# A change to a kernel

A Trainium2 kernel in Tile. Each change is traced through the code before it is run; then its result is given, and at the end why.

## The inputs

From the reference program:

~~~python
D_MODEL = 1024
BATCH = 1
SEQ = 512
DEPTH = 2
ATT_HEADS = 8
ATT_HEAD_DIM = 64
ATT_WIDTH = ATT_HEADS * ATT_HEAD_DIM
DILATED_PATTERNS = ((128, 1), (512, 4), (2048, 16))
ATT_BLOCK = 128
ROPE_THETA = 500000.0
ROPE_DIM = ATT_HEAD_DIM // 4
MLSTM_HEADS = 4
MLSTM_HEAD_DIM = 128
MLSTM_WIDTH = MLSTM_HEADS * MLSTM_HEAD_DIM
MLSTM_CHUNK = 64
CONV_WIDTH = 4
FORGET_BIAS = 3.0
D_FF = 4 * D_MODEL
NORM_EPS = 1e-6
COL_AQ = 0
COL_AK = COL_AQ + ATT_WIDTH
COL_AV = COL_AK + ATT_WIDTH
COL_MQ = COL_AV + ATT_WIDTH
COL_MK = COL_MQ + MLSTM_WIDTH
COL_MV = COL_MK + MLSTM_WIDTH
COL_MO = COL_MV + MLSTM_WIDTH
COL_MI = COL_MO + MLSTM_WIDTH
COL_MF = COL_MI + MLSTM_HEADS
COL_GA = COL_MF + MLSTM_HEADS
COL_GB = COL_GA + D_MODEL
D_IN = COL_GB + D_MODEL
GRID_W = 64
CTX_LEN = 256
N_MIXERS = 4
Q_BLOCK = 128
ROPE_BASE = 10000.0
EPS = 1e-6
F32 = jnp.float32
MLA_HEADS = 16
MLA_Q_RANK = 384
MLA_KV_RANK = 256
MLA_NOPE = 64
MLA_ROPE = 32
MLA_V = 64
MLA_WIDTH = MLA_HEADS * MLA_V
def setup_inputs(seed=0):
    out = dict(first_inputs(seed))
    for name, value in second_inputs(seed + 1).items():
        if name != "x":
            out[name + "_2"] = value
    return out
def setup_inputs(seed=0):
    import zlib
    import numpy as np
    out = dict(_drawn_inputs(seed))
    spreads = {}
    factors = {'conv_b': 5.617,
     'mlstm_norm_w': 2.667,
     'ada_b_2': 2.739,
     'mla_q_norm_2': 8.0,
     'mla_w_uq_2': 3.212,
     'mla_kv_norm_2': 8.0,
     'gla_b_gf_2': 6.236,
     'gla_b_gb_2': 7.545,
     'gla_o_norm_2': 5.84}
    for name, (base, spread) in spreads.items():
        noise = np.random.default_rng([zlib.crc32(name.encode()), seed]).standard_normal(out[name].shape)
        drawn = base * np.exp(spread * noise) if base else spread * noise
        out[name] = __import__('jax').numpy.asarray(drawn.astype(out[name].dtype))
    for name, factor in factors.items():
        out[name] = (out[name] * factor).astype(out[name].dtype)
    return out
~~~

## The kernel

This version passes the check below. Parts that the changes do not touch are left out, as marked.

~~~python
import itertools
import math
from contextlib import ExitStack
import numpy as np
import concourse.bass as bass
import concourse.tile as tile
from concourse import mybir
F32 = mybir.dt.float32
F32R = mybir.dt.float32r
I32 = mybir.dt.int32
U32 = mybir.dt.uint32
AF = mybir.ActivationFunctionType
OP = mybir.AluOpType
# ... lines 14 to 25 left out
def _wide(w, k0, c0, n=512):
    return w[k0 * 128:(k0 + 2) * 128, c0:c0 + n].reshape(2, 128, n).transpose(1, 0, 2).reshape(128, 2 * n)
def _cols(v):
    return v.reshape(-1, 128).T
def pack_layer(a, l):
    w = a["w_in"][l]
    u = [_wide(w, k, c) for c in (C_AQ, C_AK, C_AV, C_MV) for k in (0, 2, 4, 6)]
    for h in range(4):
        u += [_tall(w, c + 128 * h) for c in (C_MQ, C_MK, C_MO)]
    pa, pb, wo = a["w_proj_att"][l], a["w_proj_mlstm"][l], a["w_out"][l]
    for kh in range(2):
        for j in range(4 * kh, 4 * kh + 4):
            u += [_tall(w, C_GA + 128 * j), _tall(w, C_GB + 128 * j),
                  np.concatenate([_tall(pa, 128 * j), _tall(pb, 128 * j)], axis=1)]
        for ch in range(2):
            u += [_wide(wo, 4 * kh + k, 512 * ch) for k in (0, 2)]
    f1, f2 = a["w_ff1"][l], a["w_ff2"][l]
    for b in range(9):
        if b < 8:
            u += [_tall(f1, 512 * b + 128 * j) for j in range(4)]
        if b:
            for ch in range(2):
                u += [_wide(f2, 4 * (b - 1) + k, 512 * ch) for k in (0, 2)]
# ... lines 49 to 56 left out
def pack_mla(a):
    w, uq, ukv, wo = (a[f"mla_{n}_2"][0] for n in ("w_in", "w_uq", "w_ukv", "w_out"))
    u = [_wide(w, 2 * k, 0, 384) for k in range(4)] + [_wide(w, 2 * k, 384, 288) for k in range(4)]
# ... lines 60 to 62 left out
    q = uq.reshape(384, 16, 96)
    swap = q[:, :, 64:96].reshape(384, 16, 2, 2, 8)[:, :, :, ::-1].reshape(384, 16, 32)
    q = np.concatenate([q, swap], axis=2).reshape(384, 2048)
    for p in range(8):
        if p % 4 == 0:
            u.append(np.concatenate([_tall(kn, 128 * (p + j)) for j in range(4)], axis=1))
# ... lines 69 to 75 stand in the diff
    k, q = ([_tall(w, c + 128 * h) for h in range(4)] for c in (512, 0))
    v, gate, o = ([[_wide(m, 2 * i, c + 512 * b) for i in range(4)] for b in range(2)]
                  for m, c in ((w, 1024), (w, 2048), (wo, 0)))
    u = [_tall(np.tile(w[:, 3072:3104], (1, 4)), 0)] + k + q[0:2] + v[0] + [q[2]] + v[1] + [q[3]]
    return _units(u + gate[0] + gate[1] + o[0] + o[1])
def _units(u):
    m = np.zeros((len(u), 128, 1024), np.float32)
    for i, x in enumerate(u):
# ... lines 84 to 90 left out
def constants():
    i = np.arange(128)
    c = {"ident": np.eye(128, dtype=np.float32)}
# ... lines 94 to 97 left out
    inv = np.float32(500000.0) ** (-np.arange(0, 16, 2, dtype=np.float32) / np.float32(16))
    n = np.arange(512, dtype=np.int32)
    iv = np.float32(10000.0) ** (-np.arange(8, dtype=np.float32) / np.float32(8))
# ... lines 101 to 106 left out
    c["spread"] = np.zeros((8, 2, 128), np.float32)
    for h in range(4):
        c["spread"][h, 0, 32 * h] = c["spread"][4 + h, 1, 32 * h] = 1.0
# ... lines 110 to 143 left out
class Prog:
    def __init__(self, tc, A, ctx):
        self.tc, self.nc, self.A, self.ctx = tc, tc.nc, A, ctx
        self.const = self.pool("const", 1)
        self.res = self.pool("res", 1)
        self.raw = self.pool("raw", 2)
        self.spl = self.pool("spl", 4)
        self.sm = self.pool("sm", 4)
        self.mhalf = self.const.tile([128, 4], F32, name="mhalf")
        self.nc.gpsimd.memset(self.mhalf, -0.5)
        self.zero = self.const.tile([128, 1], F32, name="zero")
        self.nc.gpsimd.memset(self.zero, 0.0)
        self.ident = self.load(self.const, "k_ident", [128, 128], "ident")
    def pool(self, name, bufs, stack=None, **kw):
        return (stack or self.ctx).enter_context(self.tc.tile_pool(name=name, bufs=bufs, reuse_waits="tile", **kw))
    def load(self, pool, key, shape, name, dtype=F32, ap=None, **kw):
        t = pool.tile(shape, dtype, name=name, **kw)
        self.nc.sync.dma_start(t, self.A[key] if ap is None else ap)
        return t
    def rows(self, pool, ap, n, name, **kw):
        t = pool.tile([128, n], F32, name=name, **kw)
        self.nc.sync.dma_start(t, bass.AP(tensor=ap.tensor, offset=ap.offset, ap=[[0, 128], [1, n]]))
        return t
    def psum(self, st, **banks):
        self.ps = {k: (self.pool("ps" + k, n, st, space=PSUM), 512 * b) for k, (n, b) in banks.items()}
    def bank(self, k):
# ... lines 170 to 181 left out
    def split(self, hi, lo, src, scale=None):
# ... lines 183 to 195 left out
            raw = self.raw.tile([128, 1024], F32, name="raw")
            self.nc.sync.dma_start(raw[:, 0:n], units[i][:, 0:n])
            w = self.spl.tile([128, 2, 1024], F32R, name="spl")
# ... lines 199 to 204 left out
        mm(ps, lh, rh, start=start, stop=False)
        mm(ps, lh, rl, start=False, stop=False)
        mm(ps, ll, rh, start=False, stop=stop)
# ... lines 208 to 215 left out
    def norm_T(self, xs, wbc, pool, tag, dst, t):
        nc = self.nc
        xn = pool.tile([128, 1024], F32, name="xn", tag=tag)
        ssq = self.sm.tile([128, 1], F32, name="ssq")
        nc.scalar.activation(xn, xs[t], AF.Square, accum_out=ssq)
        r = self.rstd(ssq, D)
        nc.vector.scalar_tensor_tensor(xn, xs[t], r, wbc, op0=OP.mult, op1=OP.mult)
        for g in range(2):
            ps = self.bankT()
            for k in range(4):
                nc.tensor.transpose(ps[:, k * 128:(k + 1) * 128], xn[:, (4 * g + k) * 128:(4 * g + k + 1) * 128], self.ident)
            self.split(dst[g][:, 0, :, t * 128:(t + 1) * 128], dst[g][:, 1, :, t * 128:(t + 1) * 128],
                       ps.rearrange("p (k n) -> p k n", k=4))
def rms(P, dst, x, row, junk):
    ssq = P.sm.tile([128, 1], F32, name="ssq")
    P.nc.scalar.activation(junk, x, AF.Square, accum_out=ssq)
    r = P.rstd(ssq, D)
    P.nc.vector.scalar_tensor_tensor(dst, x, r, row, op0=OP.mult, op1=OP.mult)
def act_of(tiles):
    return lambda k: (tiles[k // 4][:, 0, k % 4], tiles[k // 4][:, 1, k % 4])
def trig_tables(P, ck):
    nc = P.nc
    pos = P.load(ck, "pos", [128, 4], "pos", I32)
    inv = P.load(ck, "k_inv", [128, 8], "inv")
    posf = ck.tile([128, 4], F32, name="posf")
    nc.vector.tensor_copy(posf, pos)
    ang = ck.tile([128, 2, 4, 8], F32, name="ang")
# ... lines 243 to 245 left out
    p1, p2 = 6.28125, 0.0019340515136718750
    p3 = 2.0 * math.pi - p1 - p2
    rn = ck.tile([128, 2, 4, 8], F32, name="rn")
    magic = 12582912.0
    nc.vector.tensor_scalar(rn[:, 0], ang[:, 0], 1.0 / (2.0 * math.pi), magic, op0=OP.mult, op1=OP.add)
    nc.vector.tensor_scalar(rn[:, 1], ang[:, 1], 1.0 / (2.0 * math.pi), 0.25, op0=OP.mult, op1=OP.add)
    nc.vector.tensor_scalar(rn[:, 1], rn[:, 1], magic, None, op0=OP.add)
    nc.vector.tensor_scalar(rn, rn, magic, None, op0=OP.subtract)
    for p in (p1, p2, p3):
        nc.vector.scalar_tensor_tensor(ang, rn, -p, ang, op0=OP.mult, op1=OP.add)
    nc.vector.tensor_scalar(ang[:, 1], ang[:, 1], math.pi / 2, None, op0=OP.add)
    nc.vector.tensor_scalar(ang, ang, 3.1415925, -3.1415925, op0=OP.min, op1=OP.max)
# ... lines 258 to 268 stand in the diff
    pp = P.pool("pp", 3, st)
    ck = P.pool("ck1", 1, st)
    dil = P.load(ck, "k_dil", [128, 512], "dil")
    anti = P.load(ck, "k_anti", [128, 128], "anti")
    for l in range(2):
        W = P.stream(f"wl{l}")
        if l == 0:
            norm = Norm(P, xs, A["norm_mix_w"][0], one, tmp, big)
            for t in range(4):
                norm(t)
        act = act_of(norm.dst)
        cl = P.load(tmp, f"cl{l}", [128, 73], "cl")
        b_qk, cw, cb = cl[:, 0:8], cl[:, 8:40], cl[:, 40:48]
        hb = tmp.tile([128, 24], F32, name="hb")
        nc.vector.tensor_scalar(hb, cl[:, 48:72], 0.5, None, op0=OP.mult)
        hb_mo, hb_ga, hb_gb, h_nw = hb[:, 0:4], hb[:, 4:12], hb[:, 12:20], hb[:, 20:24]
        def wide_z(c, evac):
            b = P.rows(one, A["b_in"][l][c:c + 512], 512, "bias")
            us = [W() for _ in range(4)]
            for t in range(4):
                ps = P.bankA()
                wide_acc(P, ps, us, act, t, 8)
                evac(t, ps, b)
        def tall(ps, w, a, ks, n0=0, n1=512, off=0):
            u = w.rearrange("p s (k n) -> p s k n", n=128)
            for i, k in enumerate(ks):
# ... lines 295 to 301 stand in the diff
            if l == 0 and i == 0:
                sin_b, cos_b = trig_tables(P, ck)
            if i < 2:
                z = dst.rearrange("p t (h d) -> p t h d", d=64)
                t1, t2 = z[:, :, :, 0:8], z[:, :, :, 8:16]
                ro = one.tile([128, 4, 4, 8, 8], F32, name="ro", tag="q4")
# ... lines 308 to 312 left out
                nc.vector.tensor_tensor(t2, ro[:, 2], ro[:, 3], op=OP.add)
        graw = one.tile([128, 64], F32, name="graw")
        nc.sync.dma_start(graw, A[f"wg{l}"])
        gw = one.tile([128, 2, 8, 8], F32R, name="gw")
        P.split(gw[:, 0], gw[:, 1], graw.rearrange("p (k n) -> p k n", n=8))
        psg = P.bankA()
        for k in range(8):
            hi, lo = act(k)
            P.mm3(psg[0:8], gw[:, 0, k], gw[:, 1, k], hi, lo, k == 0, k == 7)
        spread8 = P.load(one, "k_spread", [8, 2, 128], "spread8", tag="som")
        gz = one.tile([8, 512], F32, name="gz", tag="Mr")
        nc.scalar.activation(gz, psg[0:8], AF.Identity, bias=cl[0:8, 72:73])
        psr = [P.bankT() for _ in range(2)]
        for a in range(2):
            nc.tensor.matmul(psr[a], spread8[:, a], gz, start=True, stop=True)
        sp = one.tile([128, 512], F32, name="sp", tag="Mb")
        nc.scalar.activation(sp, psr[1], AF.Abs)
        nc.scalar.activation(sp, sp, AF.Exp, scale=-1.0)
        nc.scalar.activation(sp, sp, AF.Ln, bias=1.0)
        nc.vector.scalar_tensor_tensor(sp, psr[1], 0.0, sp, op0=OP.min, op1=OP.subtract)
        ar = one.tile([128, 2, 512], F32, name="ar", tag="q4")
        zb = P.zero.to_broadcast([128, 512])
        nc.vector.tensor_tensor_scan(ar[:, 1], sp, zb, 0.0, op0=OP.add, op1=OP.add)
        nc.vector.tensor_tensor(ar[:, 0], psr[0], ar[:, 1], op=OP.subtract)
        Mr = one.tile([128, 512], F32, name="Mr", tag="Mr")
        nc.vector.tensor_tensor_scan(Mr, ar[:, 0], zb, 0.0, op0=OP.max, op1=OP.max)
        nc.vector.scalar_tensor_tensor(ar[:, 1], ar[:, 1], -1.0, Mr, op0=OP.mult, op1=OP.subtract)
        psc = [P.bankT() for _ in range(2)]
# ... lines 341 to 344 left out
        aT = one.tile([128, 4, 4], F32, name="aT")
        nc.vector.tensor_copy(aT, pcv[0][:, :, :, 0])
        eT = one.tile([128, 4, 4], F32, name="eT")
        nc.scalar.activation(eT, pcv[1][:, :, :, 0], AF.Exp)
        mv = vp.tile([128, 4, 4, 129], F32, name="mv", tag="mv")
        nc.gpsimd.memset(mv[:, :, :, 128], 1.0)
        def put_mv(t, ps, b):
# ... lines 352 to 359 stand in the diff
            for hh in range(2):
                hs = slice(64 * hh, 64 * hh + 64)
                q = slice(t * 128, (t + 1) * 128)
                pss = P.bankS()
                P.mm3(pss[:, 0:w], qT[hs, 0, q], qT[hs, 1, q], kT[hs, 0, 0:w], kT[hs, 1, 0:w], True, True)
                p = pp.tile([128, 512], F32, name="p")
                mx = P.sm.tile([128, 1], F32, name="mx")
                nc.vector.tensor_tensor_reduce(p[:, 0:n], pss[:, 0:n], dil[:, 512 - n:512], 1.0, NEG, OP.add, OP.max, mx)
                nc.vector.tensor_scalar(mx, mx, -1.0, None, op0=OP.mult)
                sl = P.sm.tile([128, 1], F32, name="sl")
# ... lines 370 to 374 left out
        def weigh(hp, t, ps):
# ... lines 376 to 379 left out
            for p in ps:
# ... lines 381 to 383 left out
                pts.append(tmp.tile([128, 512], F32, name="pt"))
                nc.scalar.activation(pts[-1][:, 0:n], psp[:, 0:n], AF.Copy)
            for k in range(t + 1):
                for hh in range(2):
                    h = 2 * hp + hh
                    nc.tensor.matmul(weigh.o[64 * hh:64 * hh + 64, t * 128:(t + 1) * 128], av[:, k, h * 64:(h + 1) * 64],
                                     pts[hh][:, k * 128:(k + 1) * 128], start=(k == 0), stop=(k == t))
            if t == 3:
                P.split(yaT[:, 0, hp], yaT[:, 1, hp], weigh.o)
        def attention():
            before = None
            for hp in range(4):
                parts = []
                for i, (name, tag, scale) in enumerate((("qT", "q4", 0.125), ("kT", "k4", None))):
# ... lines 398 to 402 left out
                for t in range(4):
# ... lines 404 to 406 left out
                    before = now
# ... lines 408 to 410 left out
        def mlstm():
            for h in range(4):
# ... lines 413 to 444 left out
                def scores(t):
                    pss = P.bankS()
                    dt = tmp.tile([128, 4, 128], F32, name="dt")
                    for s in range(t + 1):
                        nc.tensor.matmul(pss[:, s * 128:(s + 1) * 128], mk[:, s * 128:(s + 1) * 128],
                                         mq[:, t * 128:(t + 1) * 128], start=True, stop=True)
                        nc.scalar.activation(dt[:, s], Md[:, t] if s == t else Mb[:, t * 128:(t + 1) * 128], AF.Exp,
                                             scale=-1.0, bias=aT[:, s, h:h + 1])
# ... lines 453 to 456 left out
                def values(t, dt):
# ... lines 458 to 460 left out
                    for s in range(t + 1):
                        nc.tensor.matmul(ps[:, t % 2, 0:129], dt[:, s], mv[:, s, h], start=(s == 0), stop=(s == t))
                    if t % 2 == 0:
                        return
                    rd = P.sm.tile([128, 2], F32, name="rd")
# ... lines 466 to 468 left out
                    ssq = P.sm.tile([128, 2], F32, name="ssq4")
                    for i in range(2):
                        nc.scalar.activation(hn[:, t2 + i], ps[:, i, 0:128], AF.Square, scale=rd[:, i:i + 1],
# ... lines 472 to 483 left out
                for t in range(4):
                    nc.tensor.transpose(pst[:, t * 128:(t + 1) * 128], hn[:, t], P.ident)
                y = tmp.tile([128, 512], F32, name="yf", tag="yf")
                nc.vector.tensor_tensor(y, pst, som, op=OP.mult)
                P.split(ybT[:, 0, h], ybT[:, 1, h], y)
# ... lines 489 to 495 stand in the diff
                    ps = P.bankA()
                    tall(ps, W(), act, range(8))
                    g = (tmp if j % 2 else pp).tile([128, 512], F32, name="tg", tag="pt" if j % 2 else "p")
                    nc.scalar.activation(g, ps, AF.Tanh, scale=0.5, bias=b[:, j:j + 1])
                    tg.append(g)
                w = W()
                mm = []
                for i, a in enumerate((ya, yb)):
                    ps = P.bankA()
                    tall(ps, w, a, range(4), off=4 * i)
                    nc.vector.scalar_tensor_tensor(tg[i], tg[i], 1.0, ps, op0=OP.add, op1=OP.mult)
                nc.vector.tensor_tensor(tg[0], tg[0], tg[1], op=OP.add)
                P.split(mx_T[:, 0, j % 4], mx_T[:, 1, j % 4], tg[0])
# ... lines 509 to 524 stand in the diff
                        ps = P.bankA()
                        tall(ps, ws[j] if ws else W(), act2, range(8), n0, n1)
                        r = tmp.tile([128, 512], F32, name="r", tag="yf")[:, n0:n1]
# ... lines 528 to 551 stand in the diff
def add_wide(P, W, a, xs, scale, done=None):
    us = {}
    order = [(ch, t) for ch in range(2) for t in range(4)]
    for ch, t in sorted(order, key=lambda p: p[::-1]) if done else order:
        if ch not in us:
            us[ch] = [W() for _ in range(2)]
        ps = P.bankA()
        wide_acc(P, ps, us[ch], a, t, 4)
        xv = xs[t][:, ch * 512:(ch + 1) * 512]
        P.nc.vector.scalar_tensor_tensor(xv, ps, scale, xv, op0=OP.mult, op1=OP.add)
        if done and ch:
            done(t)
def alternate(*parts):
    parts = list(parts)
    while parts:
        parts = [p for p in parts if next(p, parts) is not parts]
def wide_acc(P, ps, us, a, t, nk):
    for k in range(nk):
        hi, lo = a(k)
        u = us[k // 2].rearrange("p s (k n) -> p s k n", k=2)
        P.mm3(ps, hi[:, t * 128:(t + 1) * 128], lo[:, t * 128:(t + 1) * 128],
              u[:, 0, k % 2], u[:, 1, k % 2], k == 0, k == nk - 1)
class Modulation:
    def __init__(self, P):
        nc, A = P.nc, P.A
        self.P = P
        sb = P.const
        cv = P.load(sb, "cvec", [128, 8, 2], "cvec")
        self.cond = sb.tile([128, 8, 32], F32, name="cond")
        nc.gpsimd.memset(self.cond, 0.0)
        th = sb.tile([128, 8, 2], F32, name="cth")
        nc.scalar.activation(th, cv, AF.Tanh, scale=0.5)
        nc.vector.scalar_tensor_tensor(th, th, 1.0, cv, op0=OP.add, op1=OP.mult)
        nc.vector.tensor_scalar(self.cond[:, :, 0:2], th, 0.5, None, op0=OP.mult)
        self.sel = P.load(sb, "k_sel2", [128, 2], "sel2")
        self.ab = P.load(sb, "ada_b", [128, 2, 24], "ada_b")
        self.w = [None, None]
        self.m = [sb.tile([128, 24, 2], F32, name=f"mod{i}") for i in range(2)]
    def fetch(self, i, g, pool):
        w = pool.tile([128, 4, 512], F32, name="ada", tag=("mv", "av")[g % 2])
        self.P.nc.scalar.dma_start(w.rearrange("p k n -> p (k n)"), self.P.A[f"ada{i}"][g])
        self.w[g % 2] = w
    def use(self, i, g, pool, tag):
        P, nc = self.P, self.P.nc
        n, half = g // 2, g % 2
        if half == 0:
            self.ps = P.bankO()
        w = self.w[g % 2]
        for q in range(4):
            nc.tensor.matmul(self.ps[32 * q:32 * q + 32], self.cond[:, 4 * half + q], w[:, q],
                             start=(half == 0), stop=(half == 1))
        if half == 0:
            return
        m = pool.tile([128, 512], F32, name="mrow", tag=tag)
        nc.scalar.activation(m, self.ps, AF.Copy)
        pt = P.bankT()
        for j in range(4):
            nc.tensor.matmul(pt[:, 2 * j:2 * j + 2], m[:, j * 128:(j + 1) * 128], self.sel, start=True, stop=True)
        nc.vector.tensor_tensor(self.m[i][:, 4 * n:4 * n + 4], pt[:, 0:8].rearrange("p (j c) -> p j c", c=2),
                                self.ab[:, i, 4 * n:4 * n + 4, None].to_broadcast([128, 4, 2]), op=OP.add)
def spread(P, dst, cols):
    nc = P.nc
    for g in range(2):
        ps = P.bankT()
# ... lines 616 to 631 stand in the diff
        for g in range(2):
            ps = P.bankT()
            for k in range(4):
                nc.tensor.transpose(ps[:, k * 128:(k + 1) * 128], xn[:, (4 * g + k) * 128:(4 * g + k + 1) * 128], P.ident)
            for k in range(4 * g, 4 * g + 4):
                hi, lo = (v[:, o] for v in self.all(k, t > 3))
                v, b = ps[:, k % 4 * 128:(k % 4 + 1) * 128], shift[:, k:k + 1]
                nc.scalar.activation(hi, v, AF.Identity, bias=b)
                nc.vector.scalar_tensor_tensor(lo, v, b, f32(hi), op0=OP.add, op1=OP.subtract)
    def all(self, k, ctx):
        v = self.c[:, :, k] if ctx else self.x[k // 4][:, :, k % 4]
        return v[:, 0], v[:, 1]
    def still(self, t, k):
        return tuple(v[:, t % 4 * 128:(t % 4 + 1) * 128] for v in self.all(k, t > 3))
def wide(P, us, still, nk, n, tiles, evac, bank=None):
    later = None
    for t in tiles:
        ps = (bank or P.bankA)()
        for k in range(nk):
            hi, lo = still(t, k)
            u = us[k // 2][:, :, 0:2 * n].rearrange("p s (k n) -> p s k n", n=n)
            P.mm3(ps[:, 0:n], hi, lo, u[:, 0, k % 2], u[:, 1, k % 2], k == 0, k == nk - 1)
        if later:
            later()
# ... lines 656 to 667 stand in the diff
    spread(P, g, col)
def rotate(P, pool, v, tab):
    nc = P.nc
    z = v.rearrange("p (a b c) -> p a b c", a=2, b=2)
    x1, x2 = z[:, :, 0], z[:, :, 1]
    ro = pool.tile([128, 4, 2, 8], F32, name="ro")
    for i, (x, f) in enumerate(((x1, 0), (x2, 1), (x2, 0), (x1, 1))):
        nc.vector.tensor_tensor(ro[:, i], x, tab[:, f], op=OP.mult)
    nc.vector.tensor_tensor(x1, ro[:, 0], ro[:, 1], op=OP.subtract)
# ... lines 677 to 692 stand in the diff
    with ExitStack() as s1:
        P.psum(s1, A=(4, 1), T=(2, 1))
# ... lines 695 to 711 stand in the diff
                ssq = P.sm.tile([128, 1], F32, name="ssq")
                nc.scalar.activation(z[:, 0:n], ps[:, 0:n], AF.Square, accum_out=ssq)
                r = P.rstd(ssq, n)
                nc.vector.scalar_tensor_tensor(z[:, 0:n], ps[:, 0:n], r, row, op0=OP.mult, op1=OP.mult)
                if n == 256:
                    v = kr[:, 64 + 32 * t:96 + 32 * t]
                    nc.vector.tensor_copy(v, ps[:, 256:288])
                    if t < 4:
                        rotate(P, tmp, v, rope[:, t])
                def later():
                    pt = P.bankT()
                    for k in range(n // 128):
                        nc.tensor.transpose(pt[:, k * 128:(k + 1) * 128], z[:, k * 128:(k + 1) * 128], P.ident)
                    o = slice(t * 128, (t + 1) * 128)
                    P.split(dst[:, 0, :, o], dst[:, 1, :, o], pt[:, 0:n].rearrange("p (k n) -> p k n", n=128))
                return later
            return evac
        us = [W(768) for _ in range(4)]
        wide(P, us, H.still, 8, 384, TILES, low_rank(384, qn_row, cqT))
        us = [W(576) for _ in range(4)]
        wide(P, us, H.still, 8, 288, TILES, low_rank(256, kn_row, ckT))
        for j in range(8):
            w = W().rearrange("p s (k n) -> p s k n", k=8)
            for c, o, n in PARTS:
                ps = P.bankA()[:, 0:n]
                for k in range(8):
                    P.mm3(ps, w[:, 0, k], w[:, 1, k], *H.all(k, c), k == 0, k == 7)
# ... lines 739 to 751 stand in the diff
            return next(banks)()
        for c, o, n in PARTS:
            pt = P.bankT()
            for t in range(n // 128):
                c0 = 32 * (o // 128 + t)
                nc.tensor.transpose(pt[0:96, t * 128:(t + 1) * 128], kr[:, c0:c0 + 96], P.ident)
            for kT in kTs:
                P.split(kT[64:96, 0, o:o + n], kT[64:96, 1, o:o + n], pt[64:96, 0:n])
        def prepare(hp, bank=P.bankT):
            if hp % 4 == 0:
                prepare.kw = W().rearrange("p s (j k n) -> p s j k n", j=4, k=2)
            kw, qw = prepare.kw, W(768)[:, :, 0:768].rearrange("p s (i k n) -> p s i k n", i=2, k=3)
            qTs[hp] = [qp.tile([96, 2, 768], F32R, name="qT") for _ in range(2)]
            for c, o, n in PARTS:
                ps = bank()[:, 0:n]
                for k in range(2):
                    P.mm3(ps[:, 0:n], kw[:, 0, hp % 4, k], kw[:, 1, hp % 4, k],
                          ckT[:, 0, k, o:o + n], ckT[:, 1, k, o:o + n], k == 0, k == 1)
                for i in range(2):
                    kT = kTs[(2 * hp + i) % 4]
                    P.split(kT[0:64, 0, o:o + n], kT[0:64, 1, o:o + n], ps[64 * i:64 * i + 64, 0:n])
                yield
            for i in range(2):
                for c, o, n in PARTS:
                    ps = bank()[:, 0:n]
# ... lines 777 to 779 left out
                    if not c:
                        nc.vector.tensor_tensor(tab[0:32], ps[96:128], tab[96:128], op=OP.mult)
                        nc.vector.tensor_tensor(ps[64:96], ps[64:96], tab[64:96], op=OP.mult)
                        nc.vector.tensor_tensor(ps[64:96], ps[64:96], tab[0:32], op=OP.add)
                    qT = qTs[hp][i]
                    P.split(qT[:, 0, o:o + n], qT[:, 1, o:o + n], ps[0:96, 0:n], scale=96 ** -0.5)
                    yield
        qTs = {}
        alternate(prepare(0, bank))
        for b in range(2):
            us = [W()]
# ... lines 791 to 794 left out
        def softmax(hp, c, t0):
            two, m, c0 = (2, 256, 512) if c else (1, 768, 0)
            ps = []
            for i in range(2):
                qT, kT = qTs[hp][i], kTs[(2 * hp + i) % 4]
# ... lines 800 to 819 left out
        def weigh(hp, c, t0, ps):
# ... lines 821 to 824 left out
            for p in ps:
                pt = kp.tile([128, 768], F32, name="pt")
# ... lines 827 to 833 left out
            for t in range(two):
                for k in range(m // 128):
                    for i in range(2):
                        h = 2 * hp + i
                        nc.tensor.matmul(weigh.o[64 * i:64 * i + 64, (t0 + t) * 128:(t0 + t + 1) * 128],
                                         V[4 * c + k][:, h * 64:(h + 1) * 64],
# ... lines 840 to 842 left out
            if (t0 + two) * 128 == n:
                v = sg[hp][:, c0:c0 + n]
                nc.vector.tensor_tensor(v, v, weigh.o[:, 0:n], op=OP.mult)
        steps = [(hp, c, t) for hp in range(8) for c, t in ((1, 0), (0, 0), (0, 1), (0, 2), (0, 3))]
        before = None
        for hp, c, t in steps:
            if c:
                ready = prepare(hp + 1) if hp < 7 else iter(())
            now = (hp, c, t, softmax(hp, c, t))
            next(ready, None)
            if before:
                weigh(*before)
# ... lines 855 to 910 stand in the diff
    gwr = right.tile([128, 1792], F32R, name="gwr", tag="s0")
    gw, rT = gwr[:, 0:1024], gwr[:, 1024:1792]
    nc.scalar.activation(gw, gw_raw, AF.Copy)
    for p in (32, 96):
        nc.vector.tensor_tensor(gw[p:p + 32], gw_raw[p:p + 32], f32(gw[p:p + 32]), op=OP.subtract)
    qk = [right.tile([128, 3, 512], F32, name=f"qk{h}") for h in range(4)]
    kc = [accp.tile([128, 2, 256], F32, name="kc", tag="acc") for _ in range(2)]
    def tall(w, c, n):
        u = w.rearrange("p s (k n) -> p s k n", k=8)
        ps = P.bankA()[:, 0:n]
        for k in range(8):
            P.mm3(ps, u[:, 0, k], u[:, 1, k], *H.all(k, c), k == 0, k == 7)
        return ps
    def put_r(w, c, o, n):
        ps = tall(w, c, n)
        nc.scalar.activation(rT[:, o:o + n], ps, AF.Copy)
        nc.vector.tensor_tensor(rT[64:128, o:o + n], ps[64:128], f32(rT[64:128, o:o + n]), op=OP.subtract)
    def put_k(h, w, c, o, n):
        ps = tall(w, c, n)
        nc.scalar.activation(kc[h // 2][:, h % 2] if c else qk[h][:, 2], ps, AF.Copy)
    def put_q(h):
        nc.scalar.activation(qk[h][:, 1], tall(W(), 0, 512), AF.Copy, scale=128 ** -0.5)
    ws = [W() for _ in range(4)]
# ... lines 934 to 937 left out
    w = W()
    for c, o, n in PARTS:
        put_k(3, w, c, o, n)
    eg = [right.tile([128, 2, 512], F32, name=f"eg{h}") for h in range(4)]
    ex = right.tile([128, 8, 512], F32, name="ex", tag="vx")
    gc = right.tile([128, 8, 256], F32, name="gc", tag="kd")
    ec = right.tile([128, 8, 256], F32, name="ec", tag="vc")
    for i in range(8):
        for c, o, n in PARTS:
            g, e = (gc[:, i], ec[:, i]) if c else (eg[i % 4][:, i // 4], ex[:, i])
            ps = bank()[:, 0:n]
# ... lines 949 to 952 left out
        nc.scalar.activation(e, e, AF.Exp, scale=-1.0)
    for e in (ex, ec):
        nc.scalar.activation(e, e, AF.Ln, bias=1.0)
# ... lines 956 to 963 left out
    def of_ctx():
        nc.vector.tensor_tensor(gc, gc, ec, op=OP.subtract)
        pc = right.tile([128, 8, 256], F32, name="pc", tag="vc")
# ... lines 967 to 986 left out
    def dense():
# ... lines 988 to 991 left out
        for b in range(2):
            us = [W() for _ in range(4)]
# ... lines 994 to 1005 left out
        sg = gate[0] = left.tile([128, 4, 1024], F32, name="sg")
        for b in range(2):
            us = [W() for _ in range(4)]
            for t in range(4):
                v = sg[:, t, b * 512:(b + 1) * 512]
                def put(t, ps):
                    nc.scalar.activation(v, ps, AF.Tanh, scale=0.5)
                    nc.vector.scalar_tensor_tensor(v, v, 1.0, ps, op0=OP.add, op1=OP.mult)
                wide(P, us, H.still, 8, 512, (t,), put)
                yield
    held = {}
# ... lines 1017 to 1021 left out
        ps = bank().rearrange("p (t n) -> p t n", t=4)
# ... lines 1023 to 1059 left out
        held[h] = acc, kb, tot
    def tail(h):
# ... lines 1062 to 1088 left out
        ssq = P.sm.tile([128, 4], F32, name="ssq4")
# ... lines 1090 to 1094 left out
        held[h] = on
        yield
    alternate(itertools.chain(levels(0), levels(1), tail(0), levels(2), tail(1), levels(3), tail(2), tail(3)), dense())
    sg = gate[0]
    G = right.tile([128, 1024], F32, name="G", tag="qk0")
    gate_row(P, G, mod, 0)
    row = P.rows(right, A["final_g"][0], 1024, "frow", tag="qk1")
    oT = [left.tile([128, 2, 4, 512], F32R, name="oT", tag=f"hx{g}") for g in range(2)]
    for g in range(2):
        for h in (2 * g, 2 * g + 1):
            v = sg[:, :, h * 256:(h + 1) * 256]
            nc.vector.tensor_tensor(v, v, held[h], op=OP.mult)
        for t in range(4):
            ps = P.bankT()
            for k in range(4):
                nc.tensor.transpose(ps[:, k * 128:(k + 1) * 128], sg[:, t, (4 * g + k) * 128:(4 * g + k + 1) * 128], P.ident)
            d = oT[g][:, :, :, t * 128:(t + 1) * 128]
            P.split(d[:, 0], d[:, 1], ps.rearrange("p (k n) -> p k n", k=4))
    for b in range(2):
        us = [W() for _ in range(4)]
        def evac(t, ps):
            c = slice(b * 512, (b + 1) * 512)
            y = accp.tile([128, 512], F32, name="y", tag="acc")
            nc.vector.tensor_tensor(y, ps, G[:, c], op=OP.mult)
            nc.vector.tensor_tensor(xs[t][:, c], xs[t][:, c], y, op=OP.add)
            if b:
                rms(P, xs[t], xs[t], row, right.tile([128, 1024], F32, name="sq", tag=f"qk{2 + t % 2}"))
                nc.sync.dma_start(out[t * 128:(t + 1) * 128], xs[t])
        wide(P, us, lambda t, k: tuple(oT[k // 4][:, s, k % 4, t * 128:(t + 1) * 128] for s in range(2)), 8, 512, range(4), evac)
    st.close()
def program(tc, A, out):
    with ExitStack() as ctx:
# ... lines 1127 to 1135 stand in the diff
    from concourse.bass_utils import run_bass_kernel_spmd
    arrays = layout({k: np.asarray(v) for k, v in inputs.items()})
    nc = bacc.Bacc("TRN2", target_bir_lowering=False, num_devices=1)
    A = {k: nc.dram_tensor(f"in_{k}", v.shape, mybir.dt.from_np(v.dtype), kind="ExternalInput").ap()
         for k, v in arrays.items()}
    out = nc.dram_tensor("out_0", _OUT, F32, kind="ExternalOutput").ap()
    with tile.TileContext(nc) as tc:
        program(tc, A, out.rearrange("b s d -> (b s) d"))
    r = run_bass_kernel_spmd(nc, [{f"in_{k}": v for k, v in arrays.items()}], core_ids=[0])
    return r.results[0]["out_0"]
~~~

## The check

Each version is built for the chip and then run in the instruction-level simulator with its race detector on. The run must end, and the outputs must be finite and agree with the reference within bounds. A version can fail by a data race, a semaphore race, a deadlock, NaN or inf, wrong values, a read of memory that it has not written, or a refusal by the build. The simulator fills memory that was never written with NaN and refuses most reads of bytes that still belong to an earlier tile. Tile gives a tile its slot at its first write; tiles of one tag take their slots in the order in which the code first writes them, while other ready work may be reordered; a deadlock over slots is found when the kernel is built.

## Change 1, to the kernel above

~~~diff
--- before.py
+++ after.py
@@ -69,7 +69,7 @@
         u.append(np.concatenate([_tall(q, 256 * p), _tall(q, 256 * p + 128)], axis=1))
         if p == 0:
             u += [_wide(v, 0, 512 * b) for b in range(2)]
-    u += [_wide(wo, 2 * k, 512 * b) for b in range(2) for k in range(4)]
+    u += [_wide(wo, 4 * kh + k, 512 * ch) for kh in range(2) for ch in range(2) for k in (0, 2)]
     return _units(u)
 def pack_gla(a):
     w, wo = a["gla_w_in_2"][0], a["gla_w_out_2"][0]
@@ -258,11 +258,13 @@
     trig = ck.tile([128, 2, 4, 8], F32, name="trig")
     nc.scalar.activation(trig, ang, AF.Sin)
     return tuple(trig[:, i][:, :, None, :].to_broadcast([128, 4, 8, 8]) for i in range(2))
-def first_block(P, xs, mod=None, debug=None):
+def first_block(P, xs, mod, pool):
     nc, tc, A = P.nc, P.tc, P.A
     st = ExitStack()
     P.psum(st, A=(2, 1), S=(2, 1), T=(3, 1), O=(1, 1))
-    big = P.pool("big", 5, st, side="right")
+    rest = P.pool("big", 1, st, side="right")
+    def big(i, dtype=F32R):
+        return (pool if i < 3 else rest).tile([128, 2, 4, 512], dtype, name="big", tag=f"big{i}")
     vp = P.pool("vp", 1, st)
     tmp = P.pool("tmp", 2, st)
     one = P.pool("one", 1, st)
@@ -295,7 +297,7 @@
                 hi, lo = a(k)
                 P.mm3(ps[:, n0:n1], u[:, 0, off + i], u[:, 1, off + i], hi[:, n0:n1], lo[:, n0:n1],
                       i == 0, i == len(ks) - 1)
-        qk = big.tile([128, 2, 4, 512], F32, name="big")
+        qk = big(2, F32)
         av = vp.tile([128, 4, 512], F32, name="av", tag="av")
         for i, (c, dst) in enumerate(((C_AQ, qk[:, 0]), (C_AK, qk[:, 1]), (C_AV, av))):
             wide_z(c, lambda t, ps, b: nc.vector.tensor_tensor(dst[:, t], ps, b, op=OP.add))
@@ -352,8 +354,8 @@
             nc.vector.tensor_tensor(mv[:, t, :, 0:128], ps.rearrange("p (h n) -> p h n", h=4),
                                     b.rearrange("p (h n) -> p h n", h=4), op=OP.add)
         wide_z(C_MV, put_mv)
-        yaT = big.tile([128, 2, 4, 512], F32R, name="big")
-        ybT = big.tile([128, 2, 4, 512], F32R, name="big")
+        yaT = big(3)
+        ybT = big(4)
         def softmax(hp, t, qT, kT):
             n, w = (t + 1) * 128, max(256, (t + 1) * 128)
             ps = []
@@ -489,7 +491,7 @@
         alternate(attention(), mlstm())
         ya, yb = act_of([yaT]), act_of([ybT])
         for kh in range(2):
-            mx_T = big.tile([128, 2, 4, 512], F32R, name="big")
+            mx_T = big(2)
             for j in range(4 * kh, 4 * kh + 4):
                 tg = []
                 for b in (hb_ga, hb_gb):
@@ -509,16 +511,13 @@
             if kh:
                 norm = Norm(P, xs, A["norm_mlp_w"][l], one, tmp, big)
             add_wide(P, W, act_of([mx_T]), xs, 0.5, norm if kh else None)
-        if debug == "mix":
-            return st
         act2 = act_of(norm.dst)
-        if mod:
-            for g in range(2):
-                mod.fetch(l, g, vp)
+        for g in range(2):
+            mod.fetch(l, g, vp)
         fs = {}
         for b in range(9):
             if b < 8:
-                fs[b] = big.tile([128, 2, 4, 512], F32R, name="big")
+                fs[b] = big((3, 4, 2)[b % 3])
                 ws = [W() for _ in range(4)] if b == 0 else None
                 for n0, n1 in ((0, 256), (256, 512)) if b == 0 else ((0, 512),):
                     for j in range(4):
@@ -528,24 +527,35 @@
                         nc.scalar.activation(r, ps[:, n0:n1], AF.Relu)
                         nc.vector.tensor_tensor(r, r, r, op=OP.mult)
                         P.split(fs[b][:, 0, j, n0:n1], fs[b][:, 1, j, n0:n1], r)
-            if mod:
-                for g in range(12 * b // 9, 12 * (b + 1) // 9):
-                    mod.use(l, g, tmp, "u")
-                    if g + 2 < 12:
-                        mod.fetch(l, g + 2, vp)
+            for g in range(12 * b // 9, 12 * (b + 1) // 9):
+                mod.use(l, g, tmp, "u")
+                if g + 2 < 12:
+                    mod.fetch(l, g + 2, vp)
+            done = None
+            if b == 7 and l == 1:
+                H = Tokens(*(big(i) for i in (2, 0, 1)))
+                enter = Entry(P, H, mod.m[0], A["norm_g"][0], one, "q4", tmp, "qm")
+                enter.scale(1)
+                for t in range(2):
+                    ct = P.load(tmp, None, [128, 1024], "ct", ap=A["ctx"][t * 128:(t + 1) * 128], tag="qm")
+                    enter(4 + t, ct)
+            if b == 8:
+                if l == 0:
+                    norm = done = Norm(P, xs, A["norm_mix_w"][1], one, tmp, big)
+                else:
+                    enter.scale(0)
+                    enter.before = P.rows(one, A["final_norm_w"][0], 1024, "frow", tag="k4")
+                    def done(t):
+                        enter(t, xs[t])
             if b:
-                if b == 8 and l == 0:
-                    norm = Norm(P, xs, A["norm_mix_w"][1], one, tmp, big)
-                add_wide(P, W, act_of([fs.pop(b - 1)]), xs, 1.0, (None if b < 8 else norm if l == 0 else lambda t: None))
+                add_wide(P, W, act_of([fs.pop(b - 1)]), xs, 1.0, done)
         assert W.state["i"] == A[f"wl{l}"].shape[0]
-        if debug == "layer":
-            return st
     st.close()
-    return None
+    return H
 class Norm:
     def __init__(self, P, xs, w, one, tmp, big):
         self.wbc = P.rows(one, w, 1024, "wbc", tag="k4")
-        self.dst = [big.tile([128, 2, 4, 512], F32R, name="big") for _ in range(2)]
+        self.dst = [big(i) for i in range(2)]
         self.P, self.xs, self.tmp = P, xs, tmp
     def __call__(self, t):
         self.P.norm_T(self.xs, self.wbc, self.tmp, "qm", self.dst, t)
@@ -616,16 +626,9 @@
         for k in range(4):
             nc.tensor.transpose(ps[:, k * 128:(k + 1) * 128], cols[:, 4 * g + k:4 * g + k + 1].to_broadcast([128, 128]), P.ident)
         nc.scalar.activation(dst[:, g * 512:(g + 1) * 512], ps, AF.Copy)
-def normed(P, xt, row, pool, before=None):
-    xn = pool.tile([128, 1024], F32, name="xn", tag="w")
-    if before is not None:
-        rms(P, xt, xt, before, xn)
-    rms(P, xn, xt, row, xn)
-    return xn
 class Tokens:
-    def __init__(self, p0, pc, p1, tag="hc"):
-        self.c = pc.tile([128, 2, 8, 256], F32R, name="hc", tag=tag)
-        self.x = [p.tile([128, 2, 4, 512], F32R, name=f"hx{g}") for g, p in enumerate((p0, p1))]
+    def __init__(self, c, x0, x1):
+        self.c, self.x = c.rearrange("p a b n -> p (a b n)").rearrange("p (a b n) -> p a b n", a=2, b=8), (x0, x1)
     def put(self, P, xn, t, shift):
         nc = P.nc
         o = slice(t % 4 * 128, (t % 4 + 1) * 128)
@@ -656,12 +659,24 @@
         later = evac(t, ps[:, 0:n])
     if later:
         later()
-def scale_row(P, pool, mod, norm_col, c):
-    row = pool.tile([128, 1024], F32, name="row", tag="row")
-    col = P.sm.tile([128, 8], F32, name="acol")
-    P.nc.vector.scalar_tensor_tensor(col, mod[:, 8:16, c], 1.0, norm_col, op0=OP.add, op1=OP.mult)
-    spread(P, row, col)
-    return row
+class Entry:
+    def __init__(self, P, H, mod, norm_g, pool, tag, work, work_tag):
+        self.P, self.H, self.mod = P, H, mod
+        self.gcol = P.load(pool, None, [128, 8], "gcol", ap=norm_g)
+        self.pool, self.tag, self.work, self.work_tag = pool, tag, work, work_tag
+        self.row, self.before = {}, None
+    def scale(self, c):
+        row = self.row[c] = self.pool.tile([128, 1024], F32, name="row", tag=self.tag)
+        col = self.P.sm.tile([128, 8], F32, name="acol")
+        self.P.nc.vector.scalar_tensor_tensor(col, self.mod[:, 8:16, c], 1.0, self.gcol, op0=OP.add, op1=OP.mult)
+        spread(self.P, row, col)
+    def __call__(self, t, x):
+        P, c = self.P, int(t > 3)
+        xn = self.work.tile([128, 1024], F32, name="xn", tag=self.work_tag)
+        if self.before is not None:
+            rms(P, x, x, self.before, xn)
+        rms(P, xn, x, self.row[c], xn)
+        self.H.put(P, xn, t, self.mod[:, 0:8, c])
 def gate_row(P, g, mod, c):
     col = P.sm.tile([128, 8], F32, name="acol")
     P.nc.vector.tensor_scalar(col, mod[:, 16:24, c], 0.5, None, op0=OP.mult)
@@ -677,16 +692,17 @@
     nc.vector.tensor_tensor(x2, ro[:, 2], ro[:, 3], op=OP.add)
 TILES = (4, 5, 0, 1, 2, 3)
 PARTS = ((1, 512, 256), (0, 0, 512))
-def mla(P, xs, mod):
+def mla(P, xs, mod, H, before, keep):
     nc, A = P.nc, P.A
-    keep, st = ExitStack(), ExitStack()
     right = P.pool("mr", 1, keep, side="right")
     cqT = right.tile([128, 2, 3, 768], F32R, name="cqT", tag="cq")
     ckT = right.tile([128, 2, 2, 768], F32R, name="ckT", tag="ck")
     sgp = P.pool("ms", 8, keep, side="right")
     sg = [sgp.tile([128, 768], F32, name="sg") for _ in range(8)]
     W = P.stream("mla")
-    ck = P.pool("mc", 1, st)
+    vp = P.pool("mv", 6, keep, side="right")
+    st = ExitStack()
+    ck = P.pool("mc", 1, st, side="right")
     kr = ck.tile([128, 256], F32, name="kr")
     nc.gpsimd.memset(kr[:, 0:64], 0.0)
     rope = P.load(ck, "k_grid", [128, 4, 2, 2, 8], "grid")
@@ -695,17 +711,6 @@
         tmp, h1 = P.pool("m1t", 2, s1), P.pool("m1h", 1, s1)
         qn_row = P.rows(h1, A["mla_q_norm"][0], 384, "qn")
         kn_row = P.rows(h1, A["mla_kv_norm"][0], 256, "kn")
-        gcol = P.load(h1, "norm_g", [128, 8], "gcol", ap=A["norm_g"][0])
-        w3, rp = P.pool("m1w", 3, s1), P.pool("m1r", 3, s1)
-        H = Tokens(h1, P.pool("m1c", 1, s1), P.pool("m1x", 1, s1))
-        row = scale_row(P, rp, mod, gcol, 1)
-        for t in (0, 1):
-            ct = P.load(w3, None, [128, 1024], "ct", ap=A["ctx"][t * 128:(t + 1) * 128], tag="w")
-            H.put(P, normed(P, ct, row, w3), 4 + t, mod[:, 0:8, 1])
-        frow = P.rows(rp, A["final_norm_w"][0], 1024, "frow", tag="row")
-        row = scale_row(P, rp, mod, gcol, 0)
-        for t in range(4):
-            H.put(P, normed(P, xs[t], row, w3, frow), t, mod[:, 0:8, 0])
         def low_rank(n, row, dst):
             def evac(t, ps):
                 z = tmp.tile([128, 384], F32, name="lr")
@@ -739,13 +744,14 @@
                 v = sg[j][:, o:o + n]
                 nc.scalar.activation(v, ps, AF.Tanh, scale=0.5)
                 nc.vector.scalar_tensor_tensor(v, v, 1.0, ps, op0=OP.add, op1=OP.mult)
-    with ExitStack() as s2:
+    before.close()
+    with st as s2:
         P.psum(s2, S=(2, 2), T=(3, 1), O=(1, 1))
-        one = P.pool("m2o", 1, s2)
-        kTs = [one.tile([96, 2, 768], F32R, name=f"kT{i}") for i in range(4)]
+        kp, pp, one, qp = (P.pool(*x, s2) for x in (("m2k", 3), ("m2p", 3), ("m2o", 1), ("m2q", 4)))
+        kTs = [one.tile([96, 2, 768], F32R, name=f"kT{i}") for i in (2, 3, 0, 1)]
+        kTs = kTs[2:] + kTs[:2]
         tab = one.tile([128, 512], F32, name="tab")
         nc.sync.dma_start(tab[64:128], A["k_gridT"])
-        kp, qp, pp, vp = (P.pool(*x, s2) for x in (("m2k", 3), ("m2q", 4), ("m2p", 3), ("m2v", 6)))
         V = [vp.tile([128, 1024], F32, name="V") for _ in range(6)]
         banks = itertools.cycle((P.bankS, P.bankT, P.bankS))
         def bank():
@@ -855,56 +861,59 @@
             before = now
             next(ready, None)
         weigh(*before)
-        hi = right.tile([128, 6, 768], F32R, name="hi", tag="cq")
-        hi = [hi[:, j] for j in range(6)] + [vp.tile([128, 768], F32R, name="hi", tag="V") for _ in range(2)]
-        lo = [(sgp if hp else vp).tile([128, 768], F32R, name="lo", tag="sg" if hp else "V") for hp in range(8)]
+    hi = right.tile([128, 6, 768], F32R, name="hi", tag="cq")
+    hi = [hi[:, j] for j in range(6)] + [vp.tile([128, 768], F32R, name="hi", tag="V") for _ in range(2)]
+    lo = [(sgp if hp else vp).tile([128, 768], F32R, name="lo", tag="sg" if hp else "V") for hp in range(8)]
+    cs = right.tile([128, 2, 1024], F32, name="cs", tag="ck")
+    def finish(done):
         for hp in range(8):
             P.split(hi[hp], lo[hp], sg[hp])
-        cs = right.tile([128, 2, 1024], F32, name="cs", tag="ck")
         nc.sync.dma_start(cs, A["ctx"].rearrange("(t p) n -> p t n", p=128))
         G = {}
         for c in (1, 0):
             G[c] = vp.tile([128, 1024], F32, name="G", tag="V")
             gate_row(P, G[c], mod, c)
-        def still(t, k):
-            return tuple(v[k][:, t * 128:(t + 1) * 128] for v in (hi, lo))
-        for b in range(2):
-            us = [W() for _ in range(4)]
-            def evac(t, ps):
-                c = slice(b * 512, (b + 1) * 512)
-                y = vp.tile([128, 512], F32, name="y", tag="V")
-                nc.vector.tensor_tensor(y, ps, G[int(t > 3)][:, c], op=OP.mult)
+        for kh in range(2):
+            us = {}
+            order = [(ch, t) for ch in range(2) for t in TILES]
+            for ch, t in [(ch, t) for t in TILES for ch in range(2)] if kh else order:
+                if ch not in us:
+                    us[ch] = [W() for _ in range(2)]
+                c = slice(ch * 512, (ch + 1) * 512)
                 dst = xs[t] if t < 4 else cs[:, t - 4]
-                nc.vector.tensor_tensor(dst[:, c], dst[:, c], y, op=OP.add)
-            wide(P, us, still, 8, 512, TILES, evac, bank)
-    st.close()
-    return cs, keep
+                def evac(t, ps):
+                    y = vp.tile([128, 512], F32, name="y", tag="V")
+                    nc.vector.tensor_tensor(y, ps, G[int(t > 3)][:, c], op=OP.mult)
+                    nc.vector.tensor_tensor(dst[:, c], dst[:, c], y, op=OP.add)
+                wide(P, us[ch], lambda t, k: tuple(v[4 * kh + k][:, t * 128:(t + 1) * 128] for v in (hi, lo)), 4, 512,
+                     (t,), evac)
+                if kh and ch:
+                    done(t, dst)
+    return finish
 def view(ap, offset, *dims):
     return bass.AP(tensor=ap.tensor, offset=ap.offset + offset, ap=[list(ap.ap[0])] + [list(d) for d in dims])
-def gla(P, xs, cs, keep, mod, out):
+def gla(P, xs, finish, keep, mod, out):
     nc, A = P.nc, P.A
     st = ExitStack()
     P.psum(st, A=(2, 1), O=(1, 2), L=(1, 1), T=(2, 1), M=(1, 1))
     banks = itertools.cycle("LM")
     def bank():
         return P.bank(next(banks))
+    left = P.pool("gl", 1, st)
+    H = Tokens(*(left.tile([128, 2, 4, 512], F32R, name=n, tag=n) for n in ("sg", "hx0", "hx1")))
+    with ExitStack() as s1:
+        rp, w2 = P.pool("g1r", 2, s1), P.pool("g1w", 2, s1)
+        enter = Entry(P, H, mod, A["norm_g"][1], rp, "row", w2, "w")
+        for c in (1, 0):
+            enter.scale(c)
+        finish(enter)
+    keep.close()
     W = P.stream("gla")
-    left = P.pool("gl", 1, st)
     bg = P.load(left, "gla_b", [128, 8], "bg")
     mask_f = P.load(P.raw, "k_levels", [128, 7, 128], "levels", tag="raw")
     mask = left.tile([128, 7, 128], mybir.dt.uint8, name="mask")
     nc.vector.tensor_copy(mask, mask_f)
     on_row = P.rows(left, A["gla_o_norm"][0], 256, "on_row")
-    H = Tokens(left, left, left, "sg")
-    with ExitStack() as s1:
-        w3, rp = P.pool("g1w", 3, s1), P.pool("g1r", 2, s1)
-        gcol = P.load(w3, "norm_g", [128, 8], "gcol", ap=A["norm_g"][1], bufs=1)
-        rows = [scale_row(P, rp, mod, gcol, c) for c in range(2)]
-        for t in (4, 5):
-            H.put(P, normed(P, cs[:, t - 4], rows[1], w3), t, mod[:, 0:8, 1])
-        keep.close()
-        for t in range(4):
-            H.put(P, normed(P, xs[t], rows[0], w3), t, mod[:, 0:8, 0])
     right = P.pool("gr", 1, st, side="right")
     kbp, accp, kap = (P.pool(n, 2, st, side="right") for n in ("gkb", "gacc", "gka"))
     gw_raw = P.load(P.raw, "gla_g", [128, 1024], "gw_raw", tag="raw")
@@ -1127,9 +1136,10 @@
         P = Prog(tc, A, ctx)
         xs = [P.load(P.res, None, [128, 1024], f"x{t}", ap=A["x"][t * 128:(t + 1) * 128]) for t in range(4)]
         mod = Modulation(P)
-        first_block(P, xs, mod)
-        cs, keep = mla(P, xs, mod.m[0])
-        gla(P, xs, cs, keep, mod.m[1], out)
+        before, keep = ExitStack(), ExitStack()
+        H = first_block(P, xs, mod, P.pool("hx", 1, before))
+        finish = mla(P, xs, mod.m[0], H, before, keep)
+        gla(P, xs, finish, keep, mod.m[1], out)
 _OUT = (1, 512, 1024)
 def kernel(**inputs):
     import concourse.bacc as bacc
~~~

### Trace

1. Hunks in order.
 - `pack_mla`: the eight `wo` units change order to (kh, ch, k).
 - `first_block`: the 5-buffer `big` becomes single-slot tags `big0..2` in a left pool `hx` and `big3..4` in a right pool. `qk`, `yaT`, `ybT`, `mx_T`, `fs` and `Norm.dst` get fixed indices. `H` and `Entry` are built at l=1, b=7; `done` is reworked.
 - `normed` and `scale_row` go, `Entry` comes, and `Tokens` takes ready tiles.
 - `mla`: `mv` and `mc` move right, H building goes, `before.close()` appears, pools and `kTs` are reordered, and the tail becomes `finish`.
 - `gla`: H is made from `sg/hx0/hx1`, `finish(enter)` runs, then `keep.close()`.
 - `program`: the stacks are wired.

2. Do the `wo` units match their readers? The packer emits (0,0,k=0),(0,0,2),(0,1,0),(0,1,2), then kh=1. In `finish`, kh=0 walks ch=0 for all tiles, then ch=1, taking `[W() for _ in range(2)]` at each new ch. kh=1 walks (t=4,ch=0),(4,1),(5,0)...: units ch0, ch0, ch1, ch1. Eight in both places, the same order. `_wide(wo, 4*kh+k, ...)` holds row blocks 4kh+k and 4kh+k+1; `wide` with nk=4 reads `us[k//2]`, half `k%2`, against `v[4*kh+k]`. Agreed.

3. Does holding four units in kh=1 exhaust `spl`? The pool has 4 buffers. The two kh=0 units of ch=1 are last read before the first kh=1 products, and kh=0/ch=0 units earlier still. `add_wide` with `done` also takes four in all. No fifth is requested before `finish` ends, since `W = P.stream("gla")` follows it.

4. Single slots in `first_block`, layer 0. `Norm` takes 0 and 1; `qk` 2; `yaT` 3; `ybT` 4. `mx_T` (kh=0) takes 2 after attention has read `qk`. For kh=1 `mx_T` takes 2 again; its first `P.split` comes after `add_wide` of kh=0 in the code. The MLP `Norm` takes 0 and 1: the last reads of `act` are the `tall(ps, W(), act, range(8))` calls at j=7, before `add_wide` calls `norm(0)`. No writer needs something later than itself.

5. FFN indices `(3, 4, 2)[b % 3]`: b=0→3, 1→4, 2→2, 3→3, 4→4, 5→2, 6→3, 7→4. `fs.pop(b - 1)` is consumed at iteration b, so b=3 reuses slot 3 whose owner was read at b=1. Slot 3 at b=0 was `yaT`, last read at kh=1; slot 2 at b=2 was `mx_T`, read in the add before the FFN. At b=8, l=0, `Norm` claims 0 and 1 after `act2`'s last reader at b=7. Layer 1 then takes 2 (old `fs[5]`), 3 (`fs[6]`), 4 (`fs[7]`, read at b=8). All consumed earlier in code.

6. H at l=1, b=7: `Tokens(big(2), big(0), big(1))`. Slot 2 was `fs[5]`, read at b=6. H.c is written by `enter(4 + t, ct)` at b=7; H.x first at b=8 in `done`, after the b=7 products that read `act2`. Nothing asks for index 0, 1 or 2 afterwards. Closed by the `if b < 8` guard for index 2, and by `if l == 0` before `Norm` for 0 and 1.

7. Is the modulation ready at b=7? `Entry` uses `mod.m[0]`, and `mod.use(l, ...)` fills `m[0]` in layer 0, where g runs to 11 at b=8 (range 10..12). Written long before, so the order holds by data.

8. Tags of the new tiles. `row` sits on `q4` (bufs 1, 4096 bytes as `ro`): `scale(1)` at b=7, last read by `enter(5)`; `scale(0)` at b=8 follows. `frow` on `k4` replaces the MLP `wbc`, whose last read is `norm(3)`. `qm` has 2 slots: ct0, xn0, ct1, xn1; ct1 waits on ct0, which xn0's `scalar_tensor_tensor` reads before. No cycle. `gcol` is a new 32-byte tag; the sum of this phase cannot be formed from the printed lines.

9. Values in `Entry.__call__`: with `before`, `rms(P, x, x, self.before, xn)` normalises xs in place once per t, then `rms(P, xn, x, self.row[c], xn)`. The removed `normed` had the same two calls and row. For context tiles at b=7 `before` is still None, as the old code passed none. `done` fires only with ch=1, so both halves of xs[t] are final. In gla `before` stays None.

10. `Tokens.c`: 2·4·512 = 4096 elements, flattened and split a=2, b=8, n=256. `self.c[:, :, k]` gives [128,2,256]; `o` for t=4 is 0:128, t=5 128:256. In bounds, contiguous, partition dim untouched.

11. Pool lifetimes. `hx` lies below `first_block`'s left pools, which close in `st.close()`. In mla, `m1t` and `m1h` open above it and close with `s1`; then `before.close()` frees `hx`, after the gate loop's `H.all`, H's last reader. On the right: mr, ms, mv, mc; `with st as s2` closes mc last, being topmost on the right. `keep.close()` then drops mv, ms, mr after `finish`. Stack order holds on both sides.

12. `kTs` built as (2,3,0,1), then `kTs[2:] + kTs[:2]` gives 0,1,2,3. Only addresses differ.

13. V-tag in the tail: six slots. First writes in code order: lo[0], hi[6], hi[7], G[1], G[0], leaving one slot for `y`, each y read before the next is written. `lo[1]` on `sg` needs sg[0]'s release, which `P.split(hi[0], lo[0], sg[0])` gives, since lo[0] sits in V. No cycle. `hi` over `cq` and `cs` over `ck` are written after the last `weigh`.

14. Late binding: `evac` and the lambda read `c`, `dst`, `kh` at call time, and `wide` calls them at once for the single tile `(t,)`; `evac` returns None. Correct values. PSUM: `finish` runs under gla's banks, 2+2+1+2+1 = 8, using `bankA` and `bankT`, both defined there. Mla's own PSUM pools are closed by then.

15. Space. During `finish`: right 30720+24576+24576 = 79872. Left: raw 8192, spl 32768, res 16384, const about 2336, sm about 1920 (partly unseen), gl 49152+32+896+1024 = 51104, g1r 8256, g1w 8192. Total about 209024 against about 208 KiB, as the Trainium skill's SBUF page gives usable trn2 space. Only about 3,800 bytes remain, and any unprinted `left` tile would count. In mla's second phase the same pools coexist as before, near 212640 by the same estimate, so base estimates cannot be much low. Mla's first phase: 61600+49152+79872+1536+6144 = 198304. Fits on the printed lines.

16. Moved reads in gla: `mask_f` and `gw_raw` share the two `raw` slots; moving them after `finish` only puts them behind mla's last unit. `sg` and `oT` reuse tags `sg`, `hx0`, `hx1` at 16384 bytes each, matching.

17. Weighing: indices, unit order, lifetimes and values agree; the residual doubt is the narrow space during `finish`. The riskiest new access is H.x in slots 0 and 1 after `act2`, closed by `enter(t, xs[t])` coming only at b=8. The forecast is a pass.

Verdict before the run: it passes the check (chance of passing: 84 in 100).

### Result

The version passed the check.

## Why change 1 passed

A near version deadlocked:

~~~text
DeadlockException: Deadlock detected!
Tile bias_6166 (needed by I-6167, InstDMACopy from kernel.py::165) is waiting for a slot of tag 'bias' (without tag= or offset=, a tile's tag is its name) of pool 'one' (bufs=1); all of that tag's slots are held by bias_6033.
Tile wbc_5803 (needed by I-5804, InstDMACopy from kernel.py::165) is waiting for a slot of tag 'k4' of pool 'one' (bufs=1); all of that tag's slots are held by wbc_3281.
Tile big_2347 (needed by I-2446, InstActivation from kernel.py::185) is waiting for a slot of tag 'big' (without tag= or offset=, a tile's tag is its name) of pool 'hx' (bufs=3); all of that tag's slots are held by big_137, big_138, big_838.
[cut]
~~~

From that version to this one (the hunks that bear on the fault; 2 others are left out):

~~~diff
--- before.py
+++ after.py
@@ -263,8 +263,7 @@
     st = ExitStack()
     P.psum(st, A=(2, 1), S=(2, 1), T=(3, 1), O=(1, 1))
-    rest = P.pool("big", 2, st, side="right")
-    count = itertools.count(1)
-    def big(dtype=F32R):
-        return (pool if next(count) % 5 < 3 else rest).tile([128, 2, 4, 512], dtype, name="big")
+    rest = P.pool("big", 1, st, side="right")
+    def big(i, dtype=F32R):
+        return (pool if i < 3 else rest).tile([128, 2, 4, 512], dtype, name="big", tag=f"big{i}")
     vp = P.pool("vp", 1, st)
     tmp = P.pool("tmp", 2, st)
@@ -299,5 +298,5 @@
                 P.mm3(ps[:, n0:n1], u[:, 0, off + i], u[:, 1, off + i], hi[:, n0:n1], lo[:, n0:n1],
                       i == 0, i == len(ks) - 1)
-        qk = big(F32)
+        qk = big(2, F32)
         av = vp.tile([128, 4, 512], F32, name="av", tag="av")
         for i, (c, dst) in enumerate(((C_AQ, qk[:, 0]), (C_AK, qk[:, 1]), (C_AV, av))):
@@ -356,6 +355,6 @@
                                     b.rearrange("p (h n) -> p h n", h=4), op=OP.add)
         wide_z(C_MV, put_mv)
-        yaT = big()
-        ybT = big()
+        yaT = big(3)
+        ybT = big(4)
         def softmax(hp, t, qT, kT):
             n, w = (t + 1) * 128, max(256, (t + 1) * 128)
@@ -493,5 +492,5 @@
         ya, yb = act_of([yaT]), act_of([ybT])
         for kh in range(2):
-            mx_T = big()
+            mx_T = big(2)
             for j in range(4 * kh, 4 * kh + 4):
                 tg = []
@@ -557,5 +556,5 @@
     def __init__(self, P, xs, w, one, tmp, big):
         self.wbc = P.rows(one, w, 1024, "wbc", tag="k4")
-        self.dst = [big() for _ in range(2)]
+        self.dst = [big(i) for i in range(2)]
         self.P, self.xs, self.tmp = P, xs, tmp
     def __call__(self, t):
@@ -1139,5 +1138,5 @@
         mod = Modulation(P)
         before, keep = ExitStack(), ExitStack()
-        H = first_block(P, xs, mod, P.pool("hx", 3, before))
+        H = first_block(P, xs, mod, P.pool("hx", 1, before))
         finish = mla(P, xs, mod.m[0], H, before, keep)
         gla(P, xs, finish, keep, mod.m[1], out)
~~~

The easiest place to break is `mx_T` in layer 0. While it is written, `norm.dst` (0 and 1), `yaT` and `ybT` are all live, because the `kh` = 1 trip still reads `act`, `ya` and `yb`. Only the slot of `qk` is free, its last reader being attention. `mx_T = big(2)` and `qk = big(2, F32)` with `tag=f"big{i}"` put it exactly there.

The near version chose the pool by `next(count) % 5 < 3`. Calls 1 and 2 (`Norm`) go to `hx`, call 3 (`qk`) and call 4 (`yaT`) to `rest`, call 5 (`ybT`) to `hx`. Call 6, the first `mx_T`, then goes to `hx`, whose three slots are full, while the free slot of `qk` lies in `rest`. The message shows the full pool: big_2347 waits on `hx` (bufs=3), held by big_137, big_138, big_838, likely the two `Norm` tiles and `ybT`. Their releases need `kh` = 1 reads, which the code places after the `add_wide` that consumes this `mx_T`. The waits of wbc_5803 and bias_6166 are likely consequences.

The rule, from the message and the code: a tile takes a slot only of its own tag in its own pool.

On a chip. No chip run of this version is shown, and a pass in the simulator leaves that open.

The trace in hindsight. Step 4 decided it: `mx_T` takes 2 "after attention has read `qk`", and "No writer needs something later than itself". Step 5 recounts correctly (3, 4, 2, 3, 4, 2, 3, 4), as does step 6 for slots 2, 0, 1. The byte sums of step 15 add up on its own estimates: 79872 on the right, about 209024 in all, about 3,800 left. Step 17 names H.x as the riskiest access; the near run shows that `mx_T` was the tight place, which step 4 had closed. The space doubts of steps 8 and 15, which rest partly on left-out tiles, are settled by the build. Step 3 rests partly on left-out lines of the stream; the build found no deadlock over `spl`.

To carry over. When one rotating tag is split over two pools or fixed indices, list which tiles are live at each new first write and check that the freed slot is in the very pool and tag which that write asks for.
